# A change to a kernel

A Trainium2 kernel in Tile. Each change is traced through the code before it is run; then its result is given, and at the end why.

## The inputs

From the reference program:

~~~python
D_MODEL = 2048
BATCH = 1
SEQ = 256
DEPTH = 1
N_MIXERS = 3
N_HEADS = 16
HEAD_DIM = D_MODEL // N_HEADS
D_FF = 4 * D_MODEL
CONV_WIDTH = 31
MOBA_BLOCK = 256
MOBA_TOPK = 3
MOBA_Q_CHUNK = 16
FOX_Q_BLOCK = 128
NORM_EPS = 1e-6
NEG_INF = -1e30
LAYER_MIXERS = tuple(i % N_MIXERS for i in range(DEPTH))
N_CONV = LAYER_MIXERS.count(0)
N_MOBA = LAYER_MIXERS.count(1)
N_FOX = LAYER_MIXERS.count(2)
kernel_name = 'hybrid_conv_moba_fox_decoder'
_drawn_inputs = setup_inputs
def setup_inputs(seed: int = 0) -> dict:
    key = jax.random.key(seed)
    ks = iter(jax.random.split(key, 32))
    d = D_MODEL
    sd = d ** -0.5
    return {
        'x': _normal(next(ks), (BATCH, SEQ, d), 1.0),
        'c': _normal(next(ks), (BATCH, d), 1.0),
        'norm1_g': 1.0 + _normal(next(ks), (DEPTH, d), 0.02),
        'norm2_g': 1.0 + _normal(next(ks), (DEPTH, d), 0.02),
        'mod_w': _normal(next(ks), (DEPTH, d, 6 * d), 0.5 * sd),
        'mod_b': _normal(next(ks), (DEPTH, 6 * d), 0.02),
        'mlp_w1': _normal(next(ks), (DEPTH, d, D_FF), sd),
        'mlp_w2': _normal(next(ks), (DEPTH, D_FF, d), D_FF ** -0.5),
        'conv_w_in': _normal(next(ks), (N_CONV, d, 2 * d), sd),
        'conv_b_in': _normal(next(ks), (N_CONV, 2 * d), 0.02),
        'conv_dw_w': _normal(next(ks), (N_CONV, CONV_WIDTH, d), CONV_WIDTH ** -0.5),
        'conv_dw_b': _normal(next(ks), (N_CONV, d), 0.02),
        'conv_ln_g': 1.0 + _normal(next(ks), (N_CONV, d), 0.02),
        'conv_ln_b': _normal(next(ks), (N_CONV, d), 0.02),
        'conv_w_out': _normal(next(ks), (N_CONV, d, d), sd),
        'conv_b_out': _normal(next(ks), (N_CONV, d), 0.02),
        'moba_w_qkv': _normal(next(ks), (N_MOBA, d, 3 * d), sd),
        'moba_q_g': 1.0 + _normal(next(ks), (N_MOBA, HEAD_DIM), 0.02),
        'moba_k_g': 1.0 + _normal(next(ks), (N_MOBA, HEAD_DIM), 0.02),
        'moba_w_o': _normal(next(ks), (N_MOBA, d, d), sd),
        'fox_w_in': _normal(next(ks), (N_FOX, d, 4 * d + N_HEADS), sd),
        'fox_b_f': 2.0 + _normal(next(ks), (N_FOX, N_HEADS), 0.5),
        'fox_q_g': 1.0 + _normal(next(ks), (N_FOX, HEAD_DIM), 0.02),
        'fox_k_g': 1.0 + _normal(next(ks), (N_FOX, HEAD_DIM), 0.02),
        'fox_w_o': _normal(next(ks), (N_FOX, d, d), sd),
    }
def setup_inputs(seed=0):
    import zlib
    import numpy as np
    out = dict(_drawn_inputs(seed))
    spreads = {}
    factors = {'norm1_g': 4.607,
     'norm2_g': 3.335,
     'conv_b_in': 4.783,
     'conv_ln_g': 4.246,
     'conv_ln_b': 4.767,
     'conv_b_out': 2.942,
     'conv_dw_b': 7.004}
    for name, (base, spread) in spreads.items():
        noise = np.random.default_rng([zlib.crc32(name.encode()), seed]).standard_normal(out[name].shape)
        drawn = base * np.exp(spread * noise) if base else spread * noise
        out[name] = jnp.asarray(drawn.astype(out[name].dtype))
    for name, factor in factors.items():
        out[name] = (out[name] * factor).astype(out[name].dtype)
    return out
~~~

## The kernel

This version passes the check below. Parts that the changes do not touch are left out, as marked.

~~~python
from contextlib import ExitStack
from itertools import chain
import concourse.bass as bass
import concourse.tile as tile
from concourse import mybir
from concourse._compat import with_exitstack
F32 = mybir.dt.float32
F32R = mybir.dt.float32r
AF = mybir.ActivationFunctionType
ALU = mybir.AluOpType
PSUM = bass.MemoryType.PSUM
P = 128
T = 256
D = 2048
KT = D // P
# ... lines 16 to 24 left out
    ("dwb", KT), ("lng", KT), ("lnb", KT), ("b_out", KT), ("dww", KT * TAPS), ("ident", P), ("fold", 2 * P), ("same", 32),
):
    VEC[_name] = _at
    _at += _n
NVEC = _at
SH1, SC1, G1, SH2, SC2, G2 = range(6)
GROUPS = [[4 * w + b for b in range(4)] for w in (G1, SC2)]
ROWS = [nb for g in GROUPS for nb in g]
# ... lines 33 to 50 stand in the diff
ROOM = 6
COLS_IN = 3
HI_ON_DVE = (2, 5)
COLS_FIRST = 1
# ... lines 55 to 67 stand in the diff
GATES = [(2, 3)] + [(0, 2)] * 6
CHUNKS = 8
AHEAD = 5
NATIVE_AT_FIRST = [("U", 0), ("U", 1), ("B", 0)]
SUM_BY_DMA = ("U", 0)
SLOTS = [(0, name) for name in "PRCAQB"] + [(1, "P"), (0, "U")] + [(1, name) for name in "RCAQBU"]
SUMS = {"R": "C", "Q": "A", "U": "B"}
PLACES = [[(5, (0, 0, 0)), (14, (0, 0, 1)), (21, (0, 1)), (28, (0, 2))]]
# ... lines 76 to 79 left out
def conv_block(ctx: ExitStack, tc: tile.TileContext, x, vec, dwq, c_row, mod_r, mod_c, w_first, w_in, w_out, w1, w2, out):
    nc = tc.nc
    const = ctx.enter_context(tc.tile_pool(name="const", bufs=1))
    wts = ctx.enter_context(tc.tile_pool(name="wts", bufs=1))
    acts = ctx.enter_context(tc.tile_pool(name="acts", bufs=1))
    scratch = ctx.enter_context(tc.tile_pool(name="scratch", bufs=1, space=bass.MemoryType.DRAM))
    tmp = ctx.enter_context(tc.tile_pool(name="tmp", bufs=2))
    ps = ctx.enter_context(tc.tile_pool(name="ps", bufs=2, space=PSUM))
# ... lines 88 to 91 left out
    nc.scalar.dma_start(v, vec[:, 0:soon])
    early_scope = tc.tile_pool(name="early", bufs=1)
    early = early_scope.__enter__()
    v2 = early.tile([P, NVEC - soon], F32, name="v2")
    dwq_sb = early.tile([P, 32 * len(PE_TILES)], F32, name="dwq_sb")
    def col(name, j=0, n=1):
        at = VEC[name] + j
        return v[:, at : at + n] if at < soon else v2[:, at - soon : at - soon + n]
    ubufs = [early.tile([P, PAD + T + 1], F32, name=f"u{i}") for i in range(EARLY_U)]
# ... lines 101 to 117 left out
    for i in range(2):
        p = ps.tile([P, 2, 2 * T], F32, name="mm", bufs=2)
# ... lines 120 to 125 left out
    state = {"used": 0}
    modc = const.tile([P, 6 * KT], F32, name="modc")
    nc.gpsimd.memset(modc, 0.0)
    for w in (SC1, G1, SC2, G2):
        nc.vector.tensor_scalar(col("modb", w * KT, KT), col("modb", w * KT, KT), 1.0, None, op0=ALU.add)
# ... lines 131 to 135 left out
    table(AF.Abs_reciprocal_sqrt, cond[:, KT - 1, 0:1])
    def urgent():
        return tc.high_priority(offset=URGENT)
    HALF = KT // 2
    raw = {}
    parts = {}
    unsplit = {}
# ... lines 143 to 150 stand in the diff
    def source(key):
        kind = key[0]
        if kind == "mod":
            return mod_r[ROWS.index(key[1]), key[2]]
        if kind == "col":
# ... lines 156 to 163 stand in the diff
            return w1[key[1], key[2], key[3]]
        if kind == "down":
            return w2[key[1], key[2], key[3]]
# ... lines 167 to 174 stand in the diff
            tag = home(key)
            waiting[tag] += 1
            if tag == "raw":
# ... lines 178 to 190 stand in the diff
                raw[key] = v2
                with tc.issue_after(state["load"].ins):
                    state["load"] = nc.sync.dma_start(dwq_sb, dwq)
            with tc.issue_after(state["load"].ins) if "load" in state else ExitStack():
                if tag == "hl":
# ... lines 196 to 201 stand in the diff
                        state["load"] = nc.sync.dma_start(raw[key][:, HALF:], source(key)[:, HALF:])
                else:
                    state["load"] = nc.sync.dma_start(raw[key], source(key))
    def take(key):
        assert order[state["used"]] == key, (order[state["used"]], key)
        state["used"] += 1
# ... lines 208 to 214 stand in the diff
        halves = parts.setdefault(key, [])
        for h in only:
            ks = slice(h * HALF, (h + 1) * HALF)
            hi = wts.tile([P, HALF, P], F32R, name="hi", bufs=6)
            lo = wts.tile([P, HALF, P], F32R, name="lo", bufs=6)
            with tc.issue_after(state["silu"]) if key == ("out", 1, 1) else tc.issue_after(state["hi_end"]) if key == ("up", 0, 1, 0) else tc.issue_after(state["guessed"]) if key == ("up", 0, 1, 1) else tc.issue_after(state["act_copied"]) if key == ("out", 1, 0) else tc.issue_after(state["scaled"] if key[2] == 0 else state["hi_end"]) if key[0] == "out" and key[1] > 1 else ExitStack():
                state["w_hi"] = nc.scalar.activation(hi, w[:, ks, :], AF.Copy).ins
            by = nc.vector if (key, h) in ON_DVE else engine
            if key == ("up", 0, 0, 1):
                lows_due.append((lo, w[:, ks, :], hi))
                halves.append((hi, lo))
                continue
            with tc.issue_after(state["e_end"]) if key[0] == "out" and engine is nc.vector else ExitStack():
                end = by.tensor_tensor(lo, w[:, ks, :], hi.bitcast(F32), op=ALU.subtract)
            if by is nc.gpsimd:
                state["pool"] = end.ins
            halves.append((hi, lo))
    def split_act(dst, src, on_act=True):
        if on_act:
            state["hi_end"] = nc.scalar.activation(dst[:, :, 0:T], src, AF.Copy).ins
        else:
            nc.vector.tensor_copy(dst[:, :, 0:T], src)
        state["lo_end"] = nc.vector.tensor_tensor(dst[:, :, T : 2 * T], src, dst[:, :, 0:T].bitcast(F32), op=ALU.subtract).ins
    def mm(p, c, key, acts_of, ks=range(KT), merged=False):
        halves = parts[key]
        for k in ks:
            hi, lo = halves[k // HALF]
            m = acts_of[k // 2][:, k % 2, :]
            if merged:
                out_p, begin, end = p[:, c, 0:T], k == 0, k == KT - 1
                w = hi[:, k % HALF, :]
                nc.tensor.matmul(out_p, w, m[:, 0:T], start=begin, stop=False)
                nc.tensor.matmul(out_p, w, m[:, T : 2 * T], start=False, stop=False)
                state["mm_end"] = nc.tensor.matmul(out_p, lo[:, k % HALF, :], m[:, 0:T], start=False, stop=end)
                continue
            nc.tensor.matmul(p[:, c, :], hi[:, k % HALF, :], m, start=(k == 0), stop=(k == KT - 1))
            state["mm_end"] = nc.tensor.matmul(
# ... lines 252 to 257 stand in the diff
        for k in range(KT):
            hi, lo = halves[k // HALF]
            high, low = highs[k // ROOM][:, k % ROOM, begin : SHIFTS + T], lows[k // HALF][:, k % HALF, :]
            all_p, main_p = p[:, c, begin : SHIFTS + T], p[:, c, SHIFTS : SHIFTS + T]
            w = hi[:, k % HALF, :]
            nc.tensor.matmul(all_p, w, high, start=k == 0, stop=False, skip_group_check=True)
            nc.tensor.matmul(main_p, w, low, start=False, stop=False, skip_group_check=True)
            state["mm_end"] = nc.tensor.matmul(
                all_p, lo[:, k % HALF, :], high, start=False, stop=k == KT - 1, skip_group_check=True
            )
            yield
    def mm_tokens(p, job):
        for k in range(HALF):
            hi, lo = [w[:, 4 * (k % 2) : 4 * (k % 2) + 4, :].rearrange("p k n -> p (k n)")
                      for w in parts[job + (k // 4,)][k // 2 % 2]]
            at = HALF * (job[2] % 2) + k
            m = hl[at // 2][:, at % 2, :]
            for t in range(2):
                three(p[:, t, :], [m[:, n : n + P] for n in (t * P, T + t * P)], (hi, lo), at == 0, at == KT - 1)
    def three(p, x_parts, w_parts, begin, end, grouped=True):
        (x_hi, x_lo), (w_hi, w_lo) = x_parts, w_parts
        nc.tensor.matmul(p, x_hi, w_hi, start=begin, stop=False, skip_group_check=not grouped)
        nc.tensor.matmul(p, x_hi, w_lo, start=False, stop=False, skip_group_check=not grouped)
        state["three_end"] = nc.tensor.matmul(p, x_lo, w_hi, start=False, stop=end, skip_group_check=not grouped)
    def turn(k2):
        b = two()
# ... lines 284 to 286 left out
    def ordered(engine, op):
        with tc.issue_after(last_on[engine]) if engine in last_on else ExitStack():
            last_on[engine] = op().ins
# ... lines 290 to 299 left out
    def load_blocks(w, flat, by):
        engine = nc.scalar if by == "act" else nc.gpsimd
        ordered(by, lambda: engine.dma_start(w.rearrange("p (a m) -> p a m", a=4), flat.rearrange("a i g m -> (i g) a m")))
# ... lines 303 to 305 left out
    def views(dst, t, w):
        hi, lo = [dst[:, :, n : n + P].rearrange("p k (a n) -> p k a n", a=4) for n in (t * P, T + t * P)]
        return hi, lo, w.rearrange("p (a k n) -> p k a n", a=4, k=4)
    def u_high(dst, t, w):
        hi, _, src = views(dst, t, w)
        on_act_next(hi, src, AF.Copy)
    def u_low(dst, t, w):
        hi, lo, src = views(dst, t, w)
        on_dve_next(nc.vector.tensor_tensor, lo, src, hi.bitcast(F32), op=ALU.subtract)
# ... lines 315 to 322 left out
        nc.vector.tensor_tensor(lo, src, hi.bitcast(F32), op=ALU.subtract)
# ... lines 324 to 347 left out
        at = HALF * kh + k
        return [hl[at // 2][:, at % 2, n : n + P] for n in (t * P, T + t * P)]
    def whole_of(ev, k):
        _, chunk, name, s, a = ev
# ... lines 352 to 358 left out
    for at, places in enumerate(PLACES):
# ... lines 360 to 372 left out
    def needs(j):
# ... lines 374 to 376 left out
        if ev[0] == "down":
            _, chunk, n, c, a = ev
# ... lines 379 to 391 left out
        if key not in held_raw:
# ... lines 393 to 407 left out
    def load_e(chunk, s):
        key = quad_key(chunk, s, "P")
        for a in range(2):
            ks = slice(a * HALF, (a + 1) * HALF)
            ordered("pool", lambda: nc.gpsimd.dma_start(e_tiles[s][:, ks], source(key)[:, ks]))
        for a in range(2):
            ks = slice(a * HALF, (a + 1) * HALF)
# ... lines 415 to 417 left out
    def weights_of(ev):
        ks = slice(ev[4] * HALF, (ev[4] + 1) * HALF)
        if ev[0] == "down":
            _, chunk, n, c, a = ev
            return raw_of(("down", chunk // 2, 2 * n + chunk % 2, c))[:, ks]
        _, chunk, name, s, a = ev
# ... lines 424 to 426 left out
    def add_weights(ev):
        _, chunk, name, s, a = ev
        if chunk > 1 and (name, s) == SUM_BY_DMA:
            return
        ks = slice(a * HALF, (a + 1) * HALF)
# ... lines 432 to 442 left out
    def prepare_high(j):
# ... lines 444 to 446 left out
        with urgent():
            w = weights_of(ev)
            whole = native(ev)
            hi = lo = None
            if not whole:
                hi = wts.tile([P, HALF, P], F32R, name="hi", bufs=6)
                lo = wts.tile([P, HALF, P], F32R, name="lo", bufs=6)
                on_act_next(hi, w, AF.Copy)
            prepared[j] = w, whole, hi, lo
    def prepare_low(j):
# ... lines 457 to 459 left out
        w, whole, hi, lo = prepared.pop(j)
# ... lines 461 to 480 left out
    def mlp():
        tt = nc.vector.tensor_tensor
        whole = ps.tile([P, 2, 2 * T], F32, name="mm", bufs=2)
        spare = ps.tile([P, 2, 2 * T], F32, name="mm", bufs=2)
# ... lines 485 to 507 left out
        def turn(j, ticks, dst, t, b, w, by="act"):
            stored, loaded, relu, high, low = ticks
# ... lines 510 to 543 left out
        def slot(j, ev):
            _, chunk, name, s, a = ev
# ... lines 546 to 558 left out
        def down(j, ev):
            _, chunk, n, c, a = ev
# ... lines 561 to 636 left out
    def mod_chunk(nb, kg):
# ... lines 638 to 640 left out
        begin, end = b == 0 and kg == 0, b == len(group) - 1 and kg == 3
        if begin:
            mod_finish()
            row_ps.append(ps.tile([P, 512], F32, name="row", bufs=1))
# ... lines 645 to 656 left out
        row_ps.append(ps.tile([P, 512], F32, name="row", bufs=1))
# ... lines 658 to 664 left out
        p = ps.tile([P, 512], F32, name="row", bufs=1)
# ... lines 666 to 670 left out
    def mod_bias(at, n, src):
        cs = slice(at, at + n)
# ... lines 673 to 683 left out
            p = ps.tile([P, 512], F32, name="row", bufs=1)
# ... lines 685 to 692 left out
    def mod_col_halves(at):
# ... lines 694 to 696 left out
        for h in range(2):
            ks = slice(h * HALF, (h + 1) * HALF)
# ... lines 699 to 724 left out
    def mods(keys):
        for key in keys:
            if key[0] == "mod":
                mod_chunk(*key[1:])
            else:
                mod_col(key[1])
    def mcol(which, k):
        return modc[:, which * KT + k : which * KT + k + 1]
    def column_sum(p, tiles, first=True, last=True):
# ... lines 734 to 737 left out
    def inverse_root(ms, src, scale, r, then=None):
# ... lines 739 to 752 left out
        nc.vector.scalar_tensor_tensor(ms, src, EPS / scale, q, op0=ALU.add, op1=ALU.mult)
        nc.vector.scalar_tensor_tensor(r, ms, 3.0 / scale, guess, op0=ALU.subtract, op1=ALU.mult)
# ... lines 755 to 757 left out
    def ps_two():
        return ps.tile([P, 2, T], F32, name="acc", bufs=2)
    def two():
        return tmp.tile([P, 2, T], F32, name="two", bufs=6)
    def pair_of(tiles, k2):
        if tiles is xs:
# ... lines 764 to 767 left out
    hl = [None] * HALF
    def new_hl(k2):
        hl[k2] = acts.tile([P, 2, 2 * T], F32R, name="hl", bufs=HALF)
        return hl[k2]
    def scaled(k2, r):
        n = two()
        nc.vector.tensor_tensor(n, pair_of(xs, k2), spread(r), op=ALU.mult)
        return n
    def modulate(k2, n, sh, sc, h):
        for c in range(2):
            k = 2 * k2 + c
            if c and k2 in SCALED_ON_DVE:
                nc.vector.tensor_scalar(h[:, c, :], n[:, c, :], amps[sc][:, k : k + 1], mcol(sh, k), op0=ALU.mult, op1=ALU.add)
# ... lines 781 to 783 left out
    def squares(src, s=None):
        s = cp.tile([P, 4, T], F32, name="sq", bufs=1) if s is None else s
# ... lines 786 to 789 left out
    jobs = [("in", i) for i in range(KT)] + [("out", i) for i in range(HALF)]
    jobs += [("up", 0, i) for i in range(4)]
    def by_tokens(job):
        return job[0] == "up" and job[2] > 1
    quota = {("in", i): n for i, n in enumerate(LATE_IN)}
    quota.update({("out", i): LATE_OUT[i] for i in range(HALF)})
    after = {}
    for job in jobs:
        n = quota.get(job, 0)
        after[job], late = late[:n], late[n:]
        if job == ("in", KT - 1):
            rows_in_hl += after[job][ROWS_IN_HL]
            rows_early += after[job][ROWS_EARLY]
            after[job] = cols_in + after[job]
    assert not late
    def by_col(k):
# ... lines 806 to 818 stand in the diff
        if n == KT - 1:
            order += parts_early
        if job == ("out", 0):
            order += [("x", 0)]
        order += after[job]
    order += chain(*plan)
    def splits(job):
        for c in range(2):
            if job + (c,) in parts_early:
                continue
# ... lines 829 to 840 stand in the diff
    top_up()
    p = ps.tile([P, 512], F32, name="small", bufs=1)
    for k2 in range(HALF):
        s = two()
        if k2 < HALF // 2:
            nc.scalar.activation(s, pair_of(xs, k2), AF.Square)
        else:
# ... lines 848 to 851 left out
    mods(by_col(0))
    with urgent():
        part = two()[:, 0, :]
        nc.scalar.activation(part, p[:, 0:T], AF.Copy)
        p = ps.tile([P, 512], F32, name="row", bufs=1)
        nc.tensor.matmul(p[:, 0:T], ones, part, start=True, stop=True)
        r1 = start_pool.tile([P, T], F32, name="r")
        rms_factor(p[:, 0:T], p[:, T : 2 * T], r1, 32)
    def pair(p):
        return p.rearrange("p (c t) -> p c t", c=2)
    held = []
    for _ in range(2):
# ... lines 864 to 882 stand in the diff
            mod_col_halves(at)
        else:
            in_order(lambda: mod_col(at))
    def act_low(k):
        c = k % 2
        dst, src = hl[k // 2][:, c, :], scaled_out[k]
        in_order(lambda: nc.vector.tensor_tensor(dst[:, T : 2 * T], src, dst[:, 0:T].bitcast(F32), op=ALU.subtract))
    def scaled_pair(k2):
        n = two()
        in_order(lambda: nc.vector.tensor_tensor(n, pair_of(xs, k2), spread(r1), op=ALU.mult))
        return n
    for k in range(KT):
# ... lines 895 to 901 stand in the diff
            h2 = two()
# ... lines 903 to 909 stand in the diff
        h = h2[:, c, :]
        nc.scalar.activation(h, n[:, c, :], AF.Identity, scale=amps[SC1][:, k : k + 1], bias=mcol(SH1, k))
        if k == 10:
# ... lines 913 to 919 stand in the diff
    cp = conv_pool.__enter__()
    cv_pool = tc.tile_pool(name="cvs", bufs=1, side="right")
    cvp = cv_pool.__enter__()
    cvs = [cvp.tile([P, 4, T], F32, name=f"cv{i}") for i in range(4)]
    cz = cvp.tile([P, KT, 35], F32, name="cz")
    nc.gpsimd.memset(cz, 0.0)
    nc.gpsimd.tensor_copy(cz[:, :, 3], c_silu)
    def cv(k):
        return cvs[k // 4][:, k % 4, :]
    u = {}
    ubufs += [cp.tile([P, PAD + T + 1], F32, name=f"u{i}") for i in range(EARLY_U, 9)]
# ... lines 931 to 934 left out
    def tap(out, acc, ct, j):
        s, w = tap_of(ct, j)
        if j == 0:
            nc.vector.tensor_scalar(out, s, w, col("dwb", ct), op0=ALU.mult, op1=ALU.add)
        elif acc is None and ct < UNSHIFTED:
            nc.vector.tensor_scalar(out, s, w, None, op0=ALU.mult)
        elif acc is None:
            nc.vector.scalar_tensor_tensor(out, s, w, state["small"][:, T : 2 * T], op0=ALU.mult, op1=ALU.add)
        else:
            nc.vector.scalar_tensor_tensor(out, s, w, acc, op0=ALU.mult, op1=ALU.add)
    def join(out, acc, s):
        nc.vector.tensor_tensor(out, acc, s, op=ALU.add)
    def conv_steps(ct):
        acc = ps.tile([P, 2, T], F32, name="acc", bufs=2)
        rest = cp.tile([P, T], F32, name="rest", bufs=2)
# ... lines 950 to 954 left out
    on_dve = [ct for ct in range(KT) if ct not in PE_TILES and ct != POOL_TILE]
    def stream():
        tail = iter(())
        for ct in on_dve:
            steps = conv_steps(ct)
            for _ in range((TAPS - 1) // 2):
                next(steps)
                yield
                if next(tail, tail) is not tail:
                    yield
            for _ in tail:
                yield
            tail = steps
        for _ in tail:
            yield
    conv_taps = stream()
    def advance(n):
        for _ in range(n):
# ... lines 973 to 979 left out
        for at in range(done, done + n, 2):
# ... lines 981 to 997 left out
    def find_shift():
        state["small"] = ps.tile([P, 512], F32, name="small", bufs=1)
# ... lines 1000 to 1004 left out
    def add_shift(tiles, n):
        by = state["small"][:, None, T : 2 * T].to_broadcast([P, n, T])
        nc.vector.tensor_tensor(tiles, tiles, by, op=ALU.add)
    def sum_round(pairs, first=False, last=()):
# ... lines 1009 to 1019 left out
        st = ps.tile([P, 2, 2 * T], F32, name="mm", bufs=2)
# ... lines 1021 to 1029 left out
    def copy_wide(ct, on_act=(0, 1), on_dve=()):
        if ct not in wides:
            wides[ct] = cp.tile([P, 4, T + 28], F32, name="wide", bufs=2)
        for q in range(4):
            for g in range(4):
# ... lines 1035 to 1039 left out
                elif part in on_act:
                    state["act_copied"] = nc.scalar.activation(dst, src, AF.Copy).ins
    diags = {}
    def make_diag(ct):
        diags[ct] = cp.tile([P, 32, 32], F32, name="diag", bufs=2)
        at = PE_TILES.index(ct)
# ... lines 1046 to 1052 left out
    def pe_conv(ct, sq=None, between=None):
        wide = wides.pop(ct)
        diag = diags.pop(ct)
        p = ps.tile([P, 2, 2 * T], F32, name="mm", bufs=2)[:, 0, 0:T] if sq is None else ps_two()[:, 0, :]
        if sq is not None:
            nc.tensor.matmul(p, col("ident", 0, P), state["shift"], start=True, stop=False)
        for m in range(8):
            if between is not None and m == LAST_TAPS:
                between()
            for g in range(4):
                with tc.issue_after(state["stats_end"].ins) if between is not None else ExitStack():
                    state["conv_end"] = nc.tensor.matmul(
                        p[32 * g : 32 * g + 32, :], diag[:, 8 * g + m, :], wide[:, g, 4 * m : 4 * m + T],
                        start=(m == 0 and sq is None), stop=(m == 7),
                    )
        with urgent():
            if ct == 14:
                state["cv14"] = nc.vector.scalar_tensor_tensor(
                    cv(ct), p, col("dwb", ct), state["shift"], op0=ALU.add, op1=ALU.add
                ).ins
            elif sq is None:
                nc.scalar.activation(cv(ct), p, AF.Identity, bias=col("dwb", ct))
            else:
                state["cv15"] = nc.vector.tensor_scalar(cv(ct), p, col("dwb", ct), None, op0=ALU.add).ins
                nc.scalar.activation(sq, p, AF.Square, bias=col("dwb", ct))
    def gate(i, t2):
        sg = two()[:, 0, :]
        state["sg"] = nc.scalar.activation(sg, t2[:, 1, :], AF.Sigmoid, bias=col("b_in", KT + i))
        u[i] = ubufs[i % len(ubufs)]
        nc.vector.scalar_tensor_tensor(
            u[i][:, PAD : PAD + T], t2[:, 0, :], col("b_in", i), sg, op0=ALU.add, op1=ALU.mult
        )
        return sg
    def mix(ct):
        pe_conv(ct)
        if ct == SHIFT - 1:
            find_shift()
    with urgent():
        split_w(jobs[HELD] + (0,), nc.gpsimd)
# ... lines 1092 to 1104 stand in the diff
        if n < HELD:
            continue
        for ct in CONV_AT.get(n, ()) + ((15,) if n == KT - 1 else ()):
            make_diag(ct)
        if n < len(jobs) - 1:
            splits(jobs[n + 1])
        else:
            for j in range(AHEAD):
                prepare(j)
        if n in COPY_AT:
            with tc.issue_after(state["sg"].ins) if n == HELD else ExitStack():
                copy_wide(COPY_AT[n])
        if n == KT - 1:
            for key in parts_early:
                unsplit[key] = take(key)
# ... lines 1120 to 1125 stand in the diff
            sums = ps.tile([P, 2, 2 * T], F32, name="mm", bufs=2)
        plain = kind == "up" and job[1] == 0 and i < UNSCALED
        if job == ("up", 0, 0):
            first = mm_shifted(p, 0, job + (0,), False)
            for _ in range(SIDE):
                next(first)
            shift_row(shown.pop(job + (0,)))
            fold_shift()
            for _ in chain(first, mm_shifted(p, 1, job + (1,))):
                pass
        elif plain:
            for _ in chain(*[mm_shifted(p, c, job + (c,)) for c in range(2)]):
                pass
        elif job in K_OUTER:
            for k2 in range(HALF):
                for c in range(2):
                    mm(p, c, job + (c,), hl, range(2 * k2, 2 * k2 + 2), True)
        elif kind == "in":
            rows = list(after[job]) if i < KT - 1 else []
# ... lines 1145 to 1157 stand in the diff
            mm_tokens(sums, job)
            state["mm_end"] = state["three_end"]
        else:
            for c in range(2):
                mm(p, c, job + (c,), hl, merged=kind == "out")
# ... lines 1163 to 1169 stand in the diff
            if n == KT - 4:
# ... lines 1171 to 1177 stand in the diff
                with tc.issue_after(state["mm_end"].ins):
                    mix(ct)
            advance(ADVANCE.get(n, 0))
            if n in PAIRS_AT:
                pool_pairs(PAIRS_AT[n])
            if n == KT - 2:
                with tc.issue_after(state["mm_end"].ins):
# ... lines 1185 to 1190 left out
            sq15 = two()
            with tc.issue_after(state["conv_end"].ins):
                stats(2)
            sq = cp.tile([P, 4, T], F32, name="sq", bufs=1)
            sums = two()[:, 0, :]
# ... lines 1196 to 1198 left out
            def last_sums():
                with urgent(), tc.issue_after(state["conv_end"].ins):
                    sum_round([(cv(k), sq[:, k - 12, :]) for k in (12, 13)], last=(1,))
                    sum_round([(cv(14), sq[:, 2, :])], last=(0,))
                with urgent():
                    state["sums"] = nc.scalar.activation(sums, state["small"][:, 0:T], AF.Copy).ins
            with tc.issue_after(state["stats_end"].ins):
                pe_conv(15, sq15[:, 1, :], last_sums)
            for at, after_op in enumerate(("cv14", "cv15")):
                state["e_end"] = state[after_op]
                mods(cols_in[COLS_FIRST + at : COLS_FIRST + at + 1])
                if at == 0:
                    for key in parts_early:
                        split_w(key, nc.vector)
            with tc.issue_after(state["sums"]):
                table(AF.Abs_reciprocal_sqrt, sq[:, 2, 0:1])
            rows = after[job][COLS_IN:]
# ... lines 1216 to 1218 left out
            with tc.issue_after(state["sum_end"].ins):
                mods(rows[:1])
# ... lines 1221 to 1223 left out
            room["x"] = 1
# ... lines 1225 to 1234 left out
                factor = ps.tile([P, 512], F32, name="small", bufs=1)
# ... lines 1236 to 1274 left out
        if kind == "out":
            if i == 0:
                xs = take(("x", 0))
            t2 = p[:, :, 0:T]
# ... lines 1279 to 1290 left out
            last = urgent() if i == HALF - 1 else ExitStack()
# ... lines 1292 to 1310 left out
            high = highs[-1][:, at % ROOM : at % ROOM + 2, SHIFTS:]
# ... lines 1312 to 1323 left out
            if i == IN_PSUM[0]:
                state["cond"] = []
                for h in range(2):
                    half = ps.tile([P, 2, 2 * T], F32, name="mm", bufs=2).rearrange("p a b -> p (a b)")
# ... lines 1328 to 1336 left out
            if i == HALF - 1:
              with urgent():
                mod_finish()
                cs = slice(SH2 * KT, SH2 * KT + KT)
# ... lines 1341 to 1349 left out
                sp = ps.tile([P, 512], F32, name="small", bufs=1)
# ... lines 1351 to 1353 left out
        elif kind == "up":
# ... lines 1355 to 1358 left out
            if plain:
                with urgent():
                    t2 = two()
                    a = two()
                    begin = i == 0
                    ends = slice(2 * i + begin, 2 * i + 2)
                    nc.scalar.activation(shw[:, begin:], p[:, begin:, 1], AF.Copy)
                    nc.vector.tensor_tensor(shc[:, ends], p[:, begin:, 0], shw[:, begin:], op=ALU.add)
                    nc.vector.tensor_tensor(t2, p[:, :, SHIFTS : SHIFTS + T], spread(sqacc), op=ALU.mult)
                    for c in range(2):
                        at = 2 * i + c
                        nc.scalar.activation(t2[:, c, :], t2[:, c, :], AF.Relu, bias=shc[:, at : at + 1])
                    nc.scalar.activation(a, t2, AF.Square)
# ... lines 1372 to 1374 left out
            elif i == 3:
# ... lines 1376 to 1379 left out
            mods(after[job])
            if i == 1:
                room_two = [flat_two() for _ in range(6)] + [tmp.tile([P, 512], F32, name="rowsb", bufs=1)]
                combos = {name: mp.tile([P, HALF, 2 * P], F32R, name="s", bufs=5) for name in "RCQ"}
                e_tiles += [mp.tile([P, KT, P], F32, name="s", bufs=5) for _ in range(2)]
# ... lines 1385 to 1390 left out
def kernel(x, c, norm1_g, norm2_g, mod_w, mod_b, mlp_w1, mlp_w2, conv_w_in, conv_b_in, conv_dw_w,
           conv_dw_b, conv_ln_g, conv_ln_b, conv_w_out, conv_b_out, **unused):
    import numpy as np
    import concourse.bacc as bacc
    from concourse.bass_utils import run_bass_kernel_spmd
    def cols(a):
        return np.asarray(a).reshape(-1, P).T
    def blocks(w):
        kk, n = w.shape
        return np.ascontiguousarray(w.reshape(kk // D, KT, P, n // P, P).transpose(3, 0, 2, 1, 4))
    dww = np.asarray(conv_dw_w)[0].reshape(TAPS, KT, P).transpose(2, 1, 0).reshape(P, KT * TAPS)
    taps = np.zeros((32, D), np.float32)
    taps[:TAPS] = np.asarray(conv_dw_w)[0]
    dwq = taps.reshape(8, 4, KT, 4, 32).transpose(1, 4, 2, 3, 0).reshape(P, KT, 32)[:, list(PE_TILES)]
    dwq = np.ascontiguousarray(dwq.reshape(P, 32 * len(PE_TILES)))
    pick = np.tile(np.eye(32, 4, dtype=np.float32), (4, 1))
    fold = np.zeros((P, 2 * P), np.float32)
    fold[: P // 2, :P] = fold[P // 2 :, P:] = 1.0 / 32
    m = np.asarray(mod_w)[0]
    mod_r = m.reshape(4, 4, P, 24, 512).transpose(3, 0, 2, 1, 4)[ROWS]
    mod_c = m.T.reshape(6 * KT, P, D)[COLS]
# ... lines 1412 to 1417 stand in the diff
    w2 = turned_rows.transpose(0, 5, 1, 2, 4, 3, 6)
    w2 = w2.reshape(w2.shape[:-1] + (2, 2, 4, 32)).swapaxes(-3, -2)
    w2 = np.ascontiguousarray(w2.reshape(QUARTERS, KT // 2, 2, P, KT, P))
    w1_tiles = blocks(np.asarray(mlp_w1)[0])[0 : KT // 4, 0]
    w1 = np.asarray(mlp_w1)[0].reshape(2, 2, 4, P, QUARTERS, 4, 512).transpose(4, 5, 0, 1, 3, 2, 6)
    w1 = np.ascontiguousarray(w1.reshape(QUARTERS, KT // 2, 2, P, KT, P))
    w1[0, 0:2] = w1_tiles.reshape(2, 2, P, KT, P)
    arrays = {
        "x": np.ascontiguousarray(np.asarray(x)[0].T.reshape(KT, P, T).transpose(1, 0, 2)),
        "vec": np.ascontiguousarray(np.concatenate(
            [cols(c), cols(norm1_g), cols(norm2_g), cols(mod_b), pick, cols(conv_b_in), cols(conv_dw_b),
             cols(conv_ln_g), cols(conv_ln_b), cols(conv_b_out), dww, np.eye(P, dtype=np.float32), fold, np.tile(np.eye(32, dtype=np.float32), (4, 1))], axis=1)),
        "dwq": dwq,
        "c_row": np.ascontiguousarray(np.asarray(c).reshape(1, KT, P)),
        "mod_r": np.ascontiguousarray(mod_r.reshape(len(ROWS), 4, P, KT, P)),
        "mod_c": np.ascontiguousarray(mod_c.reshape(len(COLS), P, KT, P)),
        "w_first": w_first,
        "w_in": w_in,
        "w_out": blocks(np.asarray(conv_w_out)[0])[:, 0],
# ... lines 1437 to 1440 left out
    aps = [nc.dram_tensor(n, a.shape, F32, kind="ExternalInput").ap() for n, a in arrays.items()]
    out = nc.dram_tensor("out", (P, 2, D), F32, kind="ExternalOutput").ap()
# ... lines 1443 to 1446 left out
    y = y.reshape(P, 2, KT // 2, 4, 2, 32).transpose(1, 0, 2, 4, 3, 5)
    return np.ascontiguousarray(y.reshape(T, D))[None]
~~~

## The check

Each version is built for the chip and then run in the instruction-level simulator with its race detector on. The run must end, and the outputs must be finite and agree with the reference within bounds. A version can fail by a data race, a semaphore race, a deadlock, NaN or inf, wrong values, a read of memory that it has not written, or a refusal by the build. The simulator fills memory that was never written with NaN and refuses most reads of bytes that still belong to an earlier tile. Tile gives a tile its slot at its first write; tiles of one tag take their slots in the order in which the code first writes them, while other ready work may be reordered; a deadlock over slots is found when the kernel is built. The race detector takes semaphore waits and drains, with what follows from them, as order. Queue order serves between TensorE's matmuls and transposes, except in the row-tile case below; on another engine it does not order a compute instruction's write after an earlier compute instruction's read, whatever the distance. It also counts as data races, when nothing orders them, two engines on one PSUM bank and 32-partition quadrant, reads included; two matmuls from different row tiles of one tiling mode into one bank and quadrant; and two Pool instructions in which different Q7 cores both read or both write the same 16 partitions, the cores being counted from each operand's start partition. A wait on an engine's compute instruction covers its earlier compute instructions. Most reads of SBUF or PSUM bytes last written under another tensor's name are refused, padding included.

## Change 1, to the kernel above

~~~diff
--- before.py
+++ after.py
@@ -33,18 +33,18 @@
 COLS = [w * KT + k for k in range(KT) for w in (SC1, SH1)]
 COLS += [w * KT + k for w in (SH2, G2) for k in range(KT)]
 RAW = 5
-FIRST = 4
-PE_TILES = (0, 1, 2, 10, 12, 14, 15)
+FIRST = 3
+PE_TILES = (0, 1, 2, 10, 11, 12, 14, 15)
 POOL_TILE = 9
-CONV_AT = {9: (0,), 10: (1,), 11: (2,), 12: (10,), 14: (12,), 15: (14,)}
+CONV_AT = {8: (0,), 9: (1,), 10: (2,), 12: (10,), 13: (11,), 14: (12,), 15: (14,)}
 PAIRS_AT = {9: 4, 10: 4, 11: 4, 12: 4}
-ADVANCE = {7: 24, 8: 34, 9: 34, 10: 34, 11: 34, 12: 32, 13: 37, 14: 99}
+ADVANCE = {6: 12, 7: 14, 8: 32, 9: 32, 10: 32, 11: 20, 12: 23, 13: 22, 14: 99}
 SHIFT = 2
-COPY_AT = {8: 0, 9: 1, 10: 2, 11: 10, 13: 12}
+COPY_AT = {7: 0, 8: 1, 9: 2, 11: 10, 12: 11, 13: 12}
 LAST_TAPS = 6
 PADDING = 960
 UNSHIFTED = 7
-LATE_IN = [0] * 8 + [4, 4, 4, 4, 3, 4, 1, 8]
+LATE_IN = [0] * 8 + [3, 3, 4, 5, 3, 3, 3, 8]
 LATE_OUT = [2, 1, 2, 2, 2, 2, 1, 1]
 SHIFTS = 2
 SCALED_ON_DVE = range(2, 6)
@@ -55,13 +55,18 @@
 ROWS_EARLY = slice(0, 2)
 ROWS_IN_HL = slice(2, 6)
 URGENT = 400
-HELD = 8
+HELD = 7
+QUAD = 4
+UNITS = {QUAD + n: (HELD + n, 0) for n in range(4)}
+UNITS.update({2 * QUAD + 2 * n + q: (HELD + 4 + n, q) for n in range(3) for q in range(2)})
+DONE = {i: {q for j, q in UNITS.values() if j == i} for i in range(HELD, KT)}
+NATIVE_STEPS = set(range(QUAD)) | {KT - 2, KT - 1}
 EARLY_U = 5
 UNSCALED = 2
 K_OUTER = [("out", 0), ("up", 0, 1)]
 SIDE = 14
-ON_DVE = [(("in", HELD, 0), 0), (("out", 0, 1), 1)]
-SPLIT_STEPS = range(KT - 4, KT)
+ON_DVE = [(("out", 0, 1), 1)]
+SPLIT_STEPS = range(KT - 2, KT)
 SPLIT_LOADS = [("col", w * KT + k) for k in SPLIT_STEPS for w in (SC1, SH1)] + [("first", KT - 1)]
 POOLED = [("out", i) for i in range(6)]
 IN_PSUM = range(1, 6)
@@ -143,8 +148,8 @@
     lows_due = []
     shown = {}
     order = []
-    waiting = {"raw": 0, "first": 0, "vec": 0, "x": 0, "hl": 0, "early": 0}
-    room = {"raw": RAW + 1, "first": FIRST + 1, "vec": 1, "x": 0, "hl": 0, "early": 2}
+    waiting = {"raw": 0, "first": 0, "unit": 0, "vec": 0, "x": 0, "hl": 0, "early": 0}
+    room = {"raw": RAW + 1, "first": FIRST + 1, "unit": 4, "vec": 1, "x": 0, "hl": 0, "early": 2}
     rows_in_hl = []
     rows_early = []
     todo = []
@@ -156,8 +161,10 @@
             return mod_c[COLS.index(key[1])]
         if kind == "first":
             return w_first[key[1]]
+        if kind == "unit":
+            return w_in[2 * (key[1] - HELD), :, HALF * key[2] : HALF * key[2] + HALF]
         if kind == "in":
-            return w_in[key[1] + key[2] * KT]
+            return w_in[2 * (key[1] - HELD) + key[2]]
         if kind == "out":
             return w_out[2 * key[1] + key[2]]
         if kind == "up":
@@ -167,8 +174,10 @@
         if kind == "x":
             return x
         return vec[:, soon:]
+    def halves_of(key):
+        return [h for h in range(2) if key[0] != "in" or key[1] == KT - 1 or 2 * key[2] + h not in DONE.get(key[1], ())]
     def home(key):
-        return key[0] if key[0] in ("first", "x", "vec") else "hl" if key in rows_in_hl else "early" if key in rows_early else "raw"
+        return key[0] if key[0] in ("first", "unit", "x", "vec") else "hl" if key in rows_in_hl else "early" if key in rows_early else "raw"
     def top_up():
         while todo and waiting[home(todo[0])] < room[home(todo[0])]:
             key = todo.pop(0)
@@ -178,13 +187,15 @@
                 raw[key] = wts.tile([P, KT, P], F32, name="raw", bufs=RAW)
             elif tag == "first":
                 raw[key] = start_pool.tile([P, 2 * HELD, P], F32, name="first", bufs=FIRST)
+            elif tag == "unit":
+                raw[key] = start_pool.tile([P, HALF, P], F32, name="unit", bufs=3)
             elif tag == "hl":
                 raw[key] = [
                     acts.tile([P, 2, 2 * T], F32R, name="hl", bufs=HALF).bitcast(F32).rearrange("p a (k n) -> p (a k) n", n=P)
                     for _ in range(2)
                 ]
             elif tag == "early":
-                raw[key] = cp.tile([P, KT, P], F32, name="early", bufs=2)
+                raw[key] = early.tile([P, KT, P], F32, name="early", bufs=2)
             elif tag == "x":
                 raw[key] = x_pool.tile([P, KT, T], F32, name="x1")
             else:
@@ -196,6 +207,9 @@
                     first_half = nc.sync.dma_start(raw[key][0], source(key)[:, 0:HALF])
                     with tc.issue_after(first_half.ins):
                         state["load"] = nc.sync.dma_start(raw[key][1], source(key)[:, HALF:])
+                elif key[0] == "in" and len(halves_of(key)) == 1:
+                    ks = slice(halves_of(key)[0] * HALF, halves_of(key)[0] * HALF + HALF)
+                    state["load"] = nc.sync.dma_start(raw[key][:, ks], source(key)[:, ks])
                 elif key in SPLIT_LOADS or key[0] == "down" or key[0] == "up" and key[1:3] not in [(0, n) for n in range(4)]:
                     first_half = nc.sync.dma_start(raw[key][:, 0:HALF], source(key)[:, 0:HALF])
                     with tc.issue_after(first_half.ins):
@@ -208,7 +222,10 @@
         waiting[home(key)] -= 1
         top_up()
         return raw.pop(key)
-    def split_w(key, engine, only=(0, 1)):
+    def split_w(key, engine):
+        only = halves_of(key)
+        if not only:
+            return
         w = unsplit.pop(key) if key in unsplit else take(key)
         if key == ("up", 0, 0, 0):
             shown[key] = w
@@ -252,6 +269,18 @@
                 p[:, c, T : 2 * T], lo[:, k % HALF, :], m[:, 0:T], start=False, stop=(k == KT - 1),
                 skip_group_check=True,
             )
+    def mm_quad(p, q, hi, lo, begin, end):
+        for c in range(2):
+            for kk in range(QUAD):
+                k = QUAD * q + kk
+                m = hl[k // 2][:, k % 2, :]
+                at = QUAD * c + kk
+                first, last = begin and c == kk == 0, end and kk == QUAD - 1
+                nc.tensor.matmul(p[:, c, :], hi[:, at, :], m[:, 0:T], start=first, stop=False, skip_group_check=True)
+                nc.tensor.matmul(p[:, c, :], hi[:, at, :], m[:, T : 2 * T], start=False, stop=False, skip_group_check=True)
+                state["mm_end"] = nc.tensor.matmul(
+                    p[:, c, :], lo[:, at, :], m[:, 0:T], start=False, stop=last, skip_group_check=True
+                )
     def mm_shifted(p, c, key, shifted=True):
         halves = parts[key]
         begin = 0 if shifted else SHIFTS
@@ -806,13 +835,16 @@
         return [("col", SC1 * KT + k), ("col", SH1 * KT + k)]
     def held_w(*ks):
         return [("first", k) for k in ks]
+    def unit_w(k):
+        return [("unit",) + UNITS[k]] if k in UNITS else []
     for k in range(KT):
-        order += by_col(k) + held_w(k)
+        order += by_col(k) + unit_w(k) + held_w(k)
     order += [jobs[HELD] + (0,), ("vec", 0), jobs[HELD] + (1,)]
+    wanted = {job + (c,) for job in jobs for c in range(2) if halves_of(job + (c,))}
     parts_early = [("out", 1, 0)]
     for n, job in enumerate(jobs):
         if n >= HELD and n < len(jobs) - 1:
-            order += [jobs[n + 1] + (c,) for c in range(2) if jobs[n + 1] + (c,) not in order]
+            order += [jobs[n + 1] + (c,) for c in range(2) if jobs[n + 1] + (c,) not in order and jobs[n + 1] + (c,) in wanted]
         if n == len(jobs) - 1:
             plan = script()
             order += chain(*[next(plan) for _ in range(AHEAD)])
@@ -829,12 +861,6 @@
             on_pool = job[0] == "in" or job in POOLED
             with urgent():
                 split_w(job + (c,), nc.gpsimd if on_pool else nc.vector)
-    def evac(p, cs=slice(0, 2), out=None):
-        t1 = two()[:, cs, :]
-        t2 = two()[:, cs, :] if out is None else out
-        nc.scalar.activation(t1, p[:, cs, T : 2 * T], AF.Copy)
-        nc.vector.tensor_tensor(t2, p[:, cs, 0:T], t1, op=ALU.add)
-        return t2
     early_at = order.index(("out", 0, 0))
     todo += [key for key in order[:early_at] if key not in rows_early] + rows_early
     todo += [key for key in order[early_at:] if key not in rows_early]
@@ -864,19 +890,55 @@
         p = ps.tile([P, 2, 2 * T], F32, name="mm", bufs=2)
         held += [pair(p[:, n, :]) for n in range(2)]
     held += [ps.tile([P, 2, T], F32, name="acc", bufs=2) for _ in range(2)]
-    held += [pair(ps.tile([P, 512], F32, name=name, bufs=1)) for name in ("small", "row")]
+    held += [pair(ps.tile([P, 512], F32, name="small", bufs=1))]
+    partial_tiles = [early.tile([P, KT, P], F32, name="early", bufs=2) for _ in range(2)]
+    partials = {
+        HELD + n: partial_tiles[n // 4].rearrange("p (a c b) n -> p a c (b n)", a=4, c=2)[:, n % 4] for n in range(len(UNITS) - 3)
+    }
     def in_order(op):
         with tc.issue_after(state["dve"].ins) if "dve" in state else ExitStack():
             state["dve"] = op()
-    def first_mm(k, h):
+    def halved(w, n):
+        hi = wts.tile([P, HALF, P], F32R, name="hi", bufs=6)
+        lo = wts.tile([P, HALF, P], F32R, name="lo", bufs=6)
+        nc.scalar.activation(hi[:, 0:n], w, AF.Copy)
+        nc.gpsimd.tensor_tensor(lo[:, 0:n], w, hi[:, 0:n].bitcast(F32), op=ALU.subtract)
+        return hi, lo
+    def next_on_pe(op):
+        with tc.issue_after(state["step_end"].ins) if "step_end" in state else ExitStack():
+            return op()
+    def unit_mm(k):
+        i, q = UNITS[k]
+        hi, lo = unit_parts.pop(k)
+        qs = sorted(DONE[i])
+        if q == qs[0]:
+            state["rolling"] = pair(ps.tile([P, 512], F32, name="row", bufs=1))
+        next_on_pe(lambda: mm_quad(state["rolling"], q, hi, lo, q == qs[0], q == qs[-1]))
+        state["step_end"] = state["mm_end"]
+        if q == qs[-1]:
+            nc.scalar.activation(partials[i], state["rolling"], AF.Copy)
+    def first_parts(k):
         w = take(("first", k))
-        with tc.issue_after(state["step_end"].ins) if k else ExitStack():
-            for n in range(HELD):
-                for c in range(2):
-                    step = nc.tensor.matmul(
-                        held[n][:, c, :], w[:, 2 * n + c, :], h, start=k == 0 and c == 0, stop=k == KT - 1, skip_group_check=True
-                    )
-        state["step_end"] = step
+        if k in NATIVE_STEPS:
+            return w
+        return [halved(w[:, HELD * n : HELD * n + HELD], HELD) for n in range(2)]
+    def first_mm(k, h, w):
+        def into(j):
+            return held[j // 2][:, j % 2, :]
+        def passes():
+            if k in NATIVE_STEPS:
+                return [(into(j), w[:, j, :], h) for j in range(2 * HELD)]
+            h_hi, h_lo = [hl[k // 2][:, k % 2, n : n + T] for n in (0, T)]
+            high = [(into(j), w[j // HELD][0][:, j % HELD, :], h) for j in range(2 * HELD) for h in (h_hi, h_lo)]
+            return high + [(into(j), w[j // HELD][1][:, j % HELD, :], h_hi) for j in range(2 * HELD)]
+        def multiply():
+            for n, (p, a, b) in enumerate(passes()):
+                step = nc.tensor.matmul(
+                    p, a, b, start=k == 0 and n % 2 == 0, stop=k == KT - 1, skip_group_check=True
+                )
+            return step
+        state["step_end"] = next_on_pe(multiply)
+    unit_parts = {}
     scaled_out = {}
     def take_col(at):
         if ("col", at) in SPLIT_LOADS:
@@ -895,7 +957,7 @@
         c = k % 2
         if k:
             take_col(SC1 * KT + k)
-        if k and k not in SPLIT_STEPS:
+        if k and (k not in SPLIT_STEPS or k - 1 not in NATIVE_STEPS):
             act_low(k - 1)
         if c == 0:
             n = scaled_pair(k // 2) if k not in SPLIT_STEPS else ahead
@@ -903,7 +965,7 @@
             new_hl(k // 2)
         if k:
             take_col(SH1 * KT + k)
-        if k in SPLIT_STEPS:
+        if k in SPLIT_STEPS and k - 1 in NATIVE_STEPS:
             act_low(k - 1)
         if c and k + 1 in SPLIT_STEPS:
             ahead = scaled_pair((k + 1) // 2)
@@ -913,7 +975,12 @@
             table(AF.Sigmoid, h[:, 0:1])
         state["hi_end"] = nc.scalar.activation(hl[k // 2][:, c, 0:T], h, AF.Copy).ins
         scaled_out[k] = h
-        first_mm(k, h)
+        if k in UNITS:
+            unit_parts[k] = halved(take(unit_w(k)[0]), HALF)
+        w = first_parts(k)
+        if k in UNITS:
+            unit_mm(k)
+        first_mm(k, h, w)
     act_low(KT - 1)
     start_scope.__exit__(None, None, None)
     conv_pool = tc.tile_pool(name="conv", bufs=1)
@@ -1092,13 +1159,13 @@
         take(("vec", 0))
         with tc.issue_after(state["w_hi"]):
             gate(0, held[0])
-        for i in range(1, 6):
+        for i in range(1, HELD - 2):
             gate(i, held[i])
         with tc.issue_after(state["sg"].ins):
             split_w(jobs[HELD] + (1,), nc.gpsimd)
-        with tc.issue_after(state["w_hi"]):
-            gate(6, held[6])
-        gate(7, held[7])
+        for i in range(HELD - 2, HELD):
+            with tc.issue_after(state["w_hi"]):
+                gate(i, held[i])
     advance(ADVANCE[HELD - 1])
     nc.vector.tensor_scalar(col("lng", 0, KT), col("lng", 0, KT), -4.0, None, op0=ALU.mult)
     for n, job in enumerate(jobs):
@@ -1120,6 +1187,8 @@
         kind, i = job[0], job[-1]
         if kind == "out" and i > 0:
             p = ps_two()
+        elif job == ("in", HELD):
+            p = pair(ps.tile([P, 512], F32, name="row", bufs=1))
         elif not by_tokens(job):
             p = ps.tile([P, 2, 2 * T], F32, name="mm", bufs=2)
         if by_tokens(job) and i == 2:
@@ -1145,13 +1214,19 @@
             if i == KT - 1:
                 state["e_end"] = state["copied"]
                 mods(cols_in[:COLS_FIRST])
-            for c in range(2) if i < KT - 1 else (1, 0):
-                for ks in (range(HALF), range(HALF, KT)):
-                    mm(p, c, job + (c,), hl, ks, i == KT - 1)
+            if i < KT - 1:
+                qs = [q for q in range(KT // QUAD) if q not in DONE[i]]
+                p2 = p if i == HELD else pair(p[:, 0, :])
+                for n_at, q in enumerate(qs):
+                    half = q % 2 if len(halves_of(job + (q // 2,))) == 2 else 0
+                    mm_quad(p2, q, *parts[job + (q // 2,)][half], n_at == 0, n_at == len(qs) - 1)
+                    some = -(-len(rows) // (len(qs) - n_at))
                     with tc.issue_after(state["mm_end"].ins):
-                        mods(rows[:1])
-                    del rows[:1]
-            if i == KT - 1:
+                        mods(rows[:some])
+                    del rows[:some]
+            else:
+                for c in (1, 0):
+                    mm(p, c, job + (c,), hl, merged=True)
                 room["hl"] = len(rows_in_hl)
                 top_up()
         elif by_tokens(job):
@@ -1163,7 +1238,9 @@
         mod_finish()
         if kind == "in":
             with urgent():
-                gate(i, evac(p, out=p[:, :, 0:T]) if i < KT - 1 else p[:, :, 0:T])
+                if i < KT - 1 and DONE[i]:
+                    nc.vector.tensor_tensor(p2, p2, partials[i], op=ALU.add)
+                gate(i, p2 if i < KT - 1 else p[:, :, 0:T])
                 if i >= KT - 2:
                     copy_wide(i, (0,), (1,) if i == KT - 1 else ())
                     state["copied"] = state["act_copied"]
@@ -1171,7 +1248,7 @@
                 add_shift(cvs[0], 4)
                 add_shift(cvs[1][:, 0:3, :], 3)
             if n == KT - 2:
-                add_shift(cvs[2][:, 2:3, :], 1)
+                add_shift(cvs[2][:, 2:4, :], 2)
             if n == KT - 1:
                 add_shift(cvs[3][:, 0:1, :], 1)
             for ct in CONV_AT.get(n, ()):
@@ -1412,6 +1489,10 @@
     w_in = blocks(np.asarray(conv_w_in)[0])[:, 0]
     tiles = [n + c * KT for n in range(HELD) for c in range(2)]
     w_first = np.ascontiguousarray(w_in[tiles].transpose(2, 1, 0, 3))
+    both = np.stack([w_in[0:KT], w_in[KT:]], 2)
+    quads = both[HELD : KT - 1].reshape(KT - 1 - HELD, P, 2, 2, 2, QUAD, P).transpose(0, 3, 1, 4, 2, 5, 6)
+    w_in = np.ascontiguousarray(np.concatenate(
+        [quads.reshape(-1, P, KT, P), both[KT - 1].transpose(1, 0, 2, 3)], axis=0))
     w2 = np.asarray(mlp_w2)[0].reshape(QUARTERS, 2, 2, 4, P, 4, 512).copy()
     turned_rows = w2.reshape(QUARTERS, 2, 2, 4, 4, 32, 4, 512).transpose(0, 1, 2, 4, 5, 3, 6, 7).reshape(w2.shape)
     turned_rows[0, 0, 0] = w2[0, 0, 0]
~~~

### Trace

1. The hunks in order.
 - Constants: `HELD` 8→7, `FIRST` 4→3, `RAW` unchanged. `PE_TILES` gains 11, and the schedules `CONV_AT`, `COPY_AT`, `ADVANCE` and `LATE_IN` shift. New: `QUAD`, `UNITS`, `DONE`, `NATIVE_STEPS`. `SPLIT_STEPS` becomes 14 and 15.
 - Loads: tag "unit" ([P, 8, 128], 3 bufs) in `start_pool`; "early" moves from `cp` to `early`; `source` uses a new `w_in` layout; single-half "in" loads.
 - `split_w` takes `halves_of(key)`; `mm_quad` is new; `evac` is removed.
 - `order` gains `unit_w(k)` and the filter `wanted`.
 - First phase: `held` loses "row"; `partial_tiles`, `halved`, `unit_mm`, `first_parts` are added, and `first_mm` is rewritten with hi/lo passes.
 - Step loop: the conditions on `act_low` change, and the unit calls are added.
 - Gates for 7 held tiles; job ("in", 7) uses PSUM tag "row"; "in" jobs use `mm_quad` plus `partials`.
 - `add_shift` covers two tiles of `cvs[2]`; the host repacks `w_in`.

2. Unit tables. `UNITS` is 4→(7,0), 5→(8,0), 6→(9,0), 7→(10,0), 8→(11,0), 9→(11,1), 10→(12,0), 11→(12,1), 12→(13,0), 13→(13,1). `DONE` is therefore {0} for 7 to 10, {0,1} for 11 to 13 and empty for 14 and 15. `len(UNITS) - 3` is 7, so `partials` has keys 7 to 13. One tile of 2048 floats per partition gives a=4 blocks of [2, 256], and n // 4 stays in 0 and 1. The shapes fit.

3. Host layout against `source`. `both[HELD : KT - 1]` has 8 jobs, transposed to (job, half of quads, P, quad, c, 4, P) and flattened to 16 rows, two per job; the last job adds rows 16 and 17. Key ("in", i, c) reads row 2*(i-7)+c, so i=15 reads 16 and 17. Within a row, a half of 8 slots is one quad with c outer and kk inner, which is `at = QUAD * c + kk`. The unit slice `HALF * key[2]` with key[2] in {0,1} picks quad 0 or 1 of row 2*(i-7). This agrees.

4. PSUM flags in `mm_quad`. Only the first matmul, c = kk = 0 with `begin`, has start set. On one 2 KiB bank that clears the bits of both halves, and c=1 then overwrites where bits are clear, as the Trainium skill's PSUM page states for groups sharing a bank. `p2` is one bank, either the "row" tile or `p[:, 0, :]`. In `first_mm` at k=0, `n` equals j and start falls on even j, one per held tile. Flags close correctly.

5. PSUM slots. `held` now takes two "mm" tiles (4 slots of use), two "acc" and "small", which is 7 entries. "row" is free for `state["rolling"]`: begun at k=4, copied to `partials` in the same step, begun again at 5, 6, 7, 8, 10, 12. Each tile is read by the copy before the next one needs the slot. Job 7 takes "row" later; `LATE_IN[7]` is 0, so no row chunk is taken inside that job. No cycle.

6. Could the "early" loads collide with `partials`? Both use tag "early", two slots. The partial tiles are first written at k=4 and k=9, while the row loads stand in `todo` after every "in" key. They may be traced inside job 13, before `tensor_tensor(p2, p2, partials[i])` of that job. They wait for the release of the partial tiles; everything that job 13 needs was queued before them on sync. Closed. That add has both tensor operands on VectorE, with `p2` in PSUM and `partials` in SBUF, so one PSUM tensor input, which is legal.

7. Slots of `hi` and `lo`. A split step needs three pairs (one unit, two first) of six. Step k+2 reuses those of step k, released by step k's matmuls. What do those matmuls themselves need? That leads to the operand `hl`.

8. The reads in `first_mm`. For k not in `NATIVE_STEPS` = {0,1,2,3,14,15}, thus k = 4 to 13:
 `h_hi, h_lo = [hl[k // 2][:, k % 2, n : n + T] for n in (0, T)]`
 and `for h in (h_hi, h_lo)` feeds both as moving operands. The read `h_lo` covers columns 256 to 511 of `hl[k // 2]`, row k % 2, for the same step k. The old `first_mm` read only `h`, so this read is new.

9. Who writes those columns? Only `act_low(k)`: `tensor_tensor(dst[:, T : 2 * T], src, dst[:, 0:T].bitcast(F32), ...)`. The ACT instruction in the step writes only `hl[k // 2][:, c, 0:T]`. The calls are `act_low(k - 1)` at step k, either the early or the later branch, and `act_low(KT - 1)` after the loop.

10. Run by hand.
 - k=3: native; `h` is read, no low needed.
 - k=4: `act_low(3)` writes `hl[1]` row 1 low. `new_hl(2)` makes a fresh tile. The hi of row 0 is written to columns 0 to 255. `unit_mm(4)` reads quad 0, which is steps 0 to 3, all of whose lows are written. Then `first_mm(4, h, w)` reads `hl[2][:, 0, 256:512]`. `act_low(4)` has not been called.
 - k=5: `act_low(4)` is called at this point, after the reads of step 4.
 - k=9, a middle trip: `act_low(8)` has run; `unit_mm` reads steps 4 to 7, fine; `first_mm(9)` reads `hl[4][:, 1, 256:512]` before `act_low(9)`.
 - k=13: same with `hl[6]`, whose low is written at k=14.

11. Could the matmuls be deferred past `act_low(k)`? `next_on_pe(multiply)` calls `op()` immediately, inside `issue_after`, which adds an edge and delays no tracing. `passes()` builds its list at once. Could reordering help? Dependencies follow program order, so the read at step k precedes the write at step k+1; the write becomes a write-after-read and must wait for the matmul. No schedule puts the write first.

12. Could the bytes have been written otherwise? `new_hl(2)` takes one of `bufs=HALF` = 8 slots, and the eight tiles of this loop are all live for the later jobs, so this tile's own row has only its hi half written. The tag-"hl" row loads come with `room["hl"]`, raised only at job 15. The low bytes are thus unwritten under this tile's name at k=4. The comprehension variable `h` is local and changes nothing.

13. Remaining places. `add_shift(cvs[2][:, 2:4, :], 2)` covers tiles 10 and 11, and 11 is convolved at `CONV_AT` 13, before job 14. SBUF space in the start phase grows by about 17 KiB (16 of partials, 1 net of unit and first), but the pools opened in left-out lines prevent a total; that doubt stays open and does not decide.

14. Weighing. Step 10 is certain on every schedule: TensorE reads `hl[2][:, 0, 256:512]` at k=4 before any instruction writes it. The simulator has NaN in such bytes, and NaN would also reach all held sums, but the read comes first. A space refusal at the build is possible but unproven. The forecast is a read of memory that was never written.

Verdict before the run: it reads memory that it has not written, or goes out of bounds (chance of passing: 4 in 100).

### Result

The version read memory that it had not written, or went out of bounds.

~~~text
RuntimeError: Attempt to read data for sbuf tensor hl_325 (id: 69) accessed memory that's uninitialized
~~~

## Trying a fix

Step 10 of the trace found this fault. The message's `hl_325` is a tile of `new_hl`, whose columns 256 to 511 only `act_low(k)` fills; `first_mm(4, h, w)` reads them while that call still waits for step 5. A repair writes the low part inside each split step.

~~~diff
--- before.py
+++ after.py
@@ -958,5 +958,5 @@
         if k:
             take_col(SC1 * KT + k)
-        if k and (k not in SPLIT_STEPS or k - 1 not in NATIVE_STEPS):
+        if k and k not in SPLIT_STEPS and k - 1 in NATIVE_STEPS:
             act_low(k - 1)
         if c == 0:
@@ -976,4 +976,6 @@
         state["hi_end"] = nc.scalar.activation(hl[k // 2][:, c, 0:T], h, AF.Copy).ins
         scaled_out[k] = h
+        if k not in NATIVE_STEPS:
+            act_low(k)
         if k in UNITS:
             unit_parts[k] = halved(take(unit_w(k)[0]), HALF)
~~~

Steps 4 to 13 now write their own low part before `first_mm` reads it; native steps keep the deferred call, so each of the 16 lows is written once. `act_low(k)` reads only the two ACT results traced just before it, and `in_order` queues it only behind VectorE work already traced, so no cycle shows. The build had already passed, so space fits, and no tile is added. The risk is a later fault that this one hid, in `partials`, the "early" slots or left-out lines. Chance of passing: 72 in 100.

The patched version passed the check.

The run confirms the in-step order: with `act_low(k)` ahead of `first_mm` for steps 4 to 13 the whole check passes, though the patched version was not run on a chip. The patch cures the fault. In those ten steps the TensorE passes that read `h_lo` now wait for the same step's VectorE subtraction, which writes what they read. The changed first condition and the added call were only tested together.

## Why change 1 failed

The deciding rule is the check's: most reads of bytes that nothing has written are refused, this matmul operand's among them. Dependencies follow code order, so a write traced later can only wait for the read. The kernel before the change had the same late `act_low`, but its `first_mm` multiplied only `h`.

That the tile named is the one of k = 4 is likely, not shown.

By the code a chip would be harmed as well: stale SBUF would be multiplied by the weights' high parts into the held sums. Not run.

The trace in hindsight. Steps 8 to 10 decided it, and they hold. Recounted, 4 to 13 are the non-native steps, the 12 KiB of "unit" plus 21 KiB of "first" against the former 32 KiB is the 1 KiB net stated, and the two "early" tiles are 16 KiB. Step 13 left the space total open because of left-out pools; the build got as far as the simulator and the patched version passed with the same pools, so that doubt is settled. Step 6's point that the row loads "may be traced inside job 13" was a guess, since the order of loads rests partly on left-out lines; nothing hung on it. No second fault was named, and none showed.

To carry over. When a multiply is changed to take a hi/lo split operand in place of the whole one, find the instruction that writes the low half and check that in program order it stands before every multiply that reads that half, whether in the same loop trip or an earlier one.
